# Expert phase: full 128-row transposes of the gathered token rows, with the unused rows of the third slot zeroed

A Trainium2 kernel in raw Bass, reviewed for correctness before it was run.

## The reference

~~~python
import jax, jax.numpy as jnp
from jax import lax
import numpy as np
D_MODEL = 1024
BATCH = 1
SEQ = 512
DEPTH = 1
DEC_BATCH = 1
DEC_SEQ = 2048
PAST_LEN = 128
N_Q_HEADS = 8
N_KV_HEADS = 2
HEAD_DIM = 64
WINDOW = 128
ATTN_BLOCK = 128
GLA_HEADS = 4
GLA_HEAD_K = 64
GLA_HEAD_V = 128
GLA_GATE_RANK = 16
GLA_GATE_NORMALIZER = 16.0
GLA_CHUNK = 16
N_EXPERTS = 16
EXPERT_HIDDEN = 1024
CAPACITY_FACTOR = 2
NORM_EPS = 1e-6
ATTN_Q_WIDTH = N_Q_HEADS * HEAD_DIM
ATTN_KV_WIDTH = N_KV_HEADS * HEAD_DIM
GLA_KEY_WIDTH = GLA_HEADS * GLA_HEAD_K
GLA_VAL_WIDTH = GLA_HEADS * GLA_HEAD_V
IN_SPLITS = (ATTN_Q_WIDTH, ATTN_KV_WIDTH, ATTN_KV_WIDTH, GLA_KEY_WIDTH, GLA_KEY_WIDTH,
             GLA_VAL_WIDTH, GLA_VAL_WIDTH, GLA_GATE_RANK, GLA_GATE_RANK, D_MODEL, D_MODEL)
IN_WIDTH = (ATTN_Q_WIDTH + 2 * ATTN_KV_WIDTH + 2 * GLA_KEY_WIDTH + 2 * GLA_VAL_WIDTH
            + 2 * GLA_GATE_RANK + 2 * D_MODEL)
kernel_name = 'hybrid_swa_gla_ec_encoder'
def rms_norm(x, w):
    xf = x.astype(jnp.float32)
    y = xf * lax.rsqrt(jnp.mean(xf * xf, axis=-1, keepdims=True) + NORM_EPS)
    return (y * w.astype(jnp.float32)).astype(x.dtype)
def split_cols(t):
    out, start = [], 0
    for w in IN_SPLITS:
        out.append(t[..., start:start + w])
        start += w
    return out
def alibi_slopes(n):
    return jnp.asarray([2.0 ** (-8.0 * (h + 1) / n) for h in range(n)], dtype=jnp.float32)
def windowed_gqa(q, k, v, sink):
    B, S = q.shape[0], q.shape[1]
    L = ATTN_BLOCK
    nb = S // L
    G = N_Q_HEADS // N_KV_HEADS
    qb = q.reshape(B, nb, L, N_KV_HEADS, G, HEAD_DIM)
    def band(t):
        tp = jnp.pad(t, ((0, 0), (L, L), (0, 0), (0, 0))).reshape(B, nb + 2, L, N_KV_HEADS, HEAD_DIM)
        return jnp.concatenate([tp[:, :-2], tp[:, 1:-1], tp[:, 2:]], axis=2)
    kw, vw = band(k), band(v)
    s = jnp.einsum('bnqhgd,bnkhd->bnhgqk', qb, kw).astype(jnp.float32) * (HEAD_DIM ** -0.5)
    dist = jnp.arange(L)[:, None] - jnp.arange(3 * L)[None, :] + L
    kpos = jnp.arange(nb)[:, None] * L + jnp.arange(3 * L)[None, :] - L
    valid = (jnp.abs(dist)[None] <= WINDOW) & ((kpos >= 0) & (kpos < S))[:, None, :]
    slopes = alibi_slopes(N_Q_HEADS).reshape(N_KV_HEADS, G)
    s = s - slopes[:, :, None, None] * jnp.abs(dist).astype(jnp.float32)
    s = jnp.where(valid[None, :, None, None], s, -jnp.inf)
    sk = sink.astype(jnp.float32).reshape(N_KV_HEADS, G)[:, :, None]
    m = jnp.maximum(s.max(-1), sk)
    p = jnp.exp(s - m[..., None])
    denom = p.sum(-1) + jnp.exp(sk - m)
    o = jnp.einsum('bnhgqk,bnkhd->bnqhgd', (p / denom[..., None]).astype(v.dtype), vw)
    return o.reshape(B, S, ATTN_Q_WIDTH)
def gla_chunked(q, k, v, log_a, strict):
    B, S, H, K = q.shape
    V = v.shape[-1]
    C = GLA_CHUNK
    n = S // C
    q = q.reshape(B, n, C, H, K)
    k = k.reshape(B, n, C, H, K)
    b = jnp.cumsum(log_a.reshape(B, n, C, H, K), axis=2)
    v = v.reshape(B, n, C, H, V)
    t_idx = jnp.arange(C)
    mask = (t_idx[:, None] > t_idx[None, :]) if strict else (t_idx[:, None] >= t_idx[None, :])
    diff = b[:, :, :, None] - b[:, :, None, :]
    decay = jnp.exp(jnp.where(mask[:, :, None, None], diff, -jnp.inf))
    A = jnp.einsum('bnthk,bnshk,bntshk->bnhts', q, k, decay)
    o_intra = jnp.einsum('bnhts,bnshv->bnthv', A, v)
    b_last = b[:, :, -1]
    kv = jnp.einsum('bnchk,bnchv->bnhkv', k * jnp.exp(b_last[:, :, None] - b), v)
    def step(state, inp):
        dec, upd = inp
        return dec[..., None] * state + upd, state
    _, s_prev = lax.scan(step, jnp.zeros((B, H, K, V), jnp.float32),
                         (jnp.exp(b_last).transpose(1, 0, 2, 3), kv.transpose(1, 0, 2, 3, 4)))
    s_prev = s_prev.transpose(1, 0, 2, 3, 4)
    o_inter = jnp.einsum('bnchk,bnhkv->bnchv', q * jnp.exp(b), s_prev)
    return (o_intra + o_inter).reshape(B, S, H, V)
def token_mixer(h, p, l):
    B, S, _ = h.shape
    f32 = jnp.float32
    (aq, ak, av, gq, gk, gv, gr, glf, glb, ga, gg) = split_cols(h @ p['w_in'][l])
    attn = windowed_gqa(aq.reshape(B, S, N_Q_HEADS, HEAD_DIM), ak.reshape(B, S, N_KV_HEADS, HEAD_DIM),
                        av.reshape(B, S, N_KV_HEADS, HEAD_DIM), p['attn_sink'][l])
    gq = gq.reshape(B, S, GLA_HEADS, GLA_HEAD_K).astype(f32) * (GLA_HEAD_K ** -0.5)
    gk = gk.reshape(B, S, GLA_HEADS, GLA_HEAD_K).astype(f32)
    gv = gv.reshape(B, S, GLA_HEADS, GLA_HEAD_V).astype(f32)
    la_f = jax.nn.log_sigmoid((glf @ p['gla_wa2_fwd'][l] + p['gla_ba_fwd'][l]).astype(f32)) / GLA_GATE_NORMALIZER
    la_b = jax.nn.log_sigmoid((glb @ p['gla_wa2_bwd'][l] + p['gla_ba_bwd'][l]).astype(f32)) / GLA_GATE_NORMALIZER
    la_f = la_f.reshape(B, S, GLA_HEADS, GLA_HEAD_K)
    la_b = la_b.reshape(B, S, GLA_HEADS, GLA_HEAD_K)
    o_f = gla_chunked(gq, gk, gv, la_f, False)
    o_b = gla_chunked(gq[:, ::-1], gk[:, ::-1], gv[:, ::-1], la_b[:, ::-1], True)[:, ::-1]
    o_g = rms_norm(o_f + o_b, p['gla_norm'][l]).astype(h.dtype).reshape(B, S, GLA_VAL_WIDTH) * jax.nn.silu(gr)
    merged = (jax.nn.sigmoid(ga) * (attn @ p['w_branch_attn'][l])
              + jax.nn.sigmoid(gg) * (o_g @ p['w_branch_gla'][l]))
    return merged @ p['w_out'][l]
def expert_choice_ffn(h, w_router, w_gate, w_up, w_down):
    B, S, D = h.shape
    T = B * S
    cap = CAPACITY_FACTOR * T // N_EXPERTS
    xf = h.reshape(T, D)
    aff = jax.nn.softmax((xf @ w_router).astype(jnp.float32), axis=-1)
    g, idx = lax.top_k(aff.T, cap)
    xs = xf[idx]
    hid = jax.nn.silu(jnp.einsum('ecd,edf->ecf', xs, w_gate)) * jnp.einsum('ecd,edf->ecf', xs, w_up)
    ys = jnp.einsum('ecf,efd->ecd', hid, w_down) * g[..., None].astype(h.dtype)
    out = jnp.zeros((T, D), h.dtype).at[idx.reshape(-1)].add(ys.reshape(-1, D))
    return out.reshape(B, S, D)
def encoder_layer(x, c, p, l):
    ada = jax.nn.silu(c) @ p['w_ada'][l] + p['b_ada'][l]
    sh1, sc1, gt1, sh2, sc2, gt2 = jnp.split(ada[:, None, :], 6, axis=-1)
    h = rms_norm(x, p['norm_pre_mix'][l]) * (1 + sc1) + sh1
    x = x + gt1 * rms_norm(token_mixer(h, p, l), p['norm_post_mix'][l])
    h = rms_norm(x, p['norm_pre_ffn'][l]) * (1 + sc2) + sh2
    y = expert_choice_ffn(h, p['w_router'][l], p['w_gate_e'][l], p['w_up_e'][l], p['w_down_e'][l])
    return x + gt2 * rms_norm(y, p['norm_post_ffn'][l])
def setup_inputs(seed: int = 0) -> dict:
    key = jax.random.key(seed)
    ks = jax.random.split(key, 26)
    nrm = jax.random.normal
    D = D_MODEL
    return {
        'x_prompt': nrm(ks[0], (BATCH, SEQ, D), jnp.float32),
        'x_sample': nrm(ks[1], (DEC_BATCH, DEC_SEQ, D), jnp.float32),
        'c_prompt': nrm(ks[2], (BATCH, D), jnp.float32),
        'c_sample': nrm(ks[3], (DEC_BATCH, D), jnp.float32),
        'w_ada': nrm(ks[4], (DEPTH, D, 6 * D), jnp.float32) * (0.5 * D ** -0.5),
        'b_ada': nrm(ks[5], (DEPTH, 6 * D), jnp.float32) * 0.02,
        'norm_pre_mix': 1.0 + 0.05 * nrm(ks[6], (DEPTH, D), jnp.float32),
        'norm_post_mix': 1.0 + 0.05 * nrm(ks[7], (DEPTH, D), jnp.float32),
        'w_in': nrm(ks[8], (DEPTH, D, IN_WIDTH), jnp.float32) * D ** -0.5,
        'attn_sink': nrm(ks[9], (DEPTH, N_Q_HEADS), jnp.float32) * 0.5,
        'gla_wa2_fwd': nrm(ks[10], (DEPTH, GLA_GATE_RANK, GLA_KEY_WIDTH), jnp.float32) * GLA_GATE_RANK ** -0.5,
        'gla_ba_fwd': nrm(ks[11], (DEPTH, GLA_KEY_WIDTH), jnp.float32) * 0.1,
        'gla_wa2_bwd': nrm(ks[12], (DEPTH, GLA_GATE_RANK, GLA_KEY_WIDTH), jnp.float32) * GLA_GATE_RANK ** -0.5,
        'gla_ba_bwd': nrm(ks[13], (DEPTH, GLA_KEY_WIDTH), jnp.float32) * 0.1,
        'gla_norm': 1.0 + 0.05 * nrm(ks[14], (DEPTH, GLA_HEAD_V), jnp.float32),
        'w_branch_attn': nrm(ks[15], (DEPTH, ATTN_Q_WIDTH, D), jnp.float32) * ATTN_Q_WIDTH ** -0.5,
        'w_branch_gla': nrm(ks[16], (DEPTH, GLA_VAL_WIDTH, D), jnp.float32) * GLA_VAL_WIDTH ** -0.5,
        'w_out': nrm(ks[17], (DEPTH, D, D), jnp.float32) * D ** -0.5,
        'norm_pre_ffn': 1.0 + 0.05 * nrm(ks[18], (DEPTH, D), jnp.float32),
        'norm_post_ffn': 1.0 + 0.05 * nrm(ks[19], (DEPTH, D), jnp.float32),
        'w_router': nrm(ks[20], (DEPTH, D, N_EXPERTS), jnp.float32) * D ** -0.5,
        'w_gate_e': nrm(ks[21], (DEPTH, N_EXPERTS, D, EXPERT_HIDDEN), jnp.float32) * D ** -0.5,
        'w_up_e': nrm(ks[22], (DEPTH, N_EXPERTS, D, EXPERT_HIDDEN), jnp.float32) * D ** -0.5,
        'w_down_e': nrm(ks[23], (DEPTH, N_EXPERTS, EXPERT_HIDDEN, D), jnp.float32) * EXPERT_HIDDEN ** -0.5,
    }
def reference(x_prompt, x_sample, c_prompt, c_sample, w_ada, b_ada, norm_pre_mix, norm_post_mix, w_in,
              attn_sink, gla_wa2_fwd, gla_ba_fwd, gla_wa2_bwd, gla_ba_bwd, gla_norm, w_branch_attn,
              w_branch_gla, w_out, norm_pre_ffn, norm_post_ffn, w_router, w_gate_e, w_up_e, w_down_e):
    p = dict(w_ada=w_ada, b_ada=b_ada, norm_pre_mix=norm_pre_mix, norm_post_mix=norm_post_mix, w_in=w_in,
             attn_sink=attn_sink, gla_wa2_fwd=gla_wa2_fwd, gla_ba_fwd=gla_ba_fwd, gla_wa2_bwd=gla_wa2_bwd,
             gla_ba_bwd=gla_ba_bwd, gla_norm=gla_norm, w_branch_attn=w_branch_attn, w_branch_gla=w_branch_gla,
             w_out=w_out, norm_pre_ffn=norm_pre_ffn, norm_post_ffn=norm_post_ffn, w_router=w_router,
             w_gate_e=w_gate_e, w_up_e=w_up_e, w_down_e=w_down_e)
    y_prompt = x_prompt
    for l in range(DEPTH):
        y_prompt = encoder_layer(y_prompt, c_prompt, p, l)
    y_sample = x_sample
    for l in range(DEPTH):
        y_sample = encoder_layer(y_sample, c_sample, p, l)
    return (y_prompt, y_sample)
_drawn_inputs = setup_inputs
def setup_inputs(seed=0):
    import zlib
    import numpy as np
    out = dict(_drawn_inputs(seed))
    spreads = {}
    factors = {'attn_sink': 2.794, 'norm_post_ffn': 3.988}
    for name, (base, spread) in spreads.items():
        noise = np.random.default_rng([zlib.crc32(name.encode()), seed]).standard_normal(out[name].shape)
        drawn = base * np.exp(spread * noise) if base else spread * noise
        out[name] = __import__('jax').numpy.asarray(drawn.astype(out[name].dtype))
    for name, factor in factors.items():
        out[name] = (out[name] * factor).astype(out[name].dtype)
    return out
~~~

## The kernel before

This version passed the check below.

Parts that the change does not touch are left out, as marked.

~~~python
from contextlib import ExitStack
import concourse.bass as bass
from concourse import mybir
from concourse.alu_op_type import AluOpType as ALU
ACT = mybir.ActivationFunctionType
AX = mybir.AxisListType.X
F32 = mybir.dt.float32
F32R = mybir.dt.float32r
BF16 = mybir.dt.bfloat16
I32 = mybir.dt.int32
U32 = mybir.dt.uint32
P = 128
D = 1024
KD = D // P
N_PROMPT, N_SAMPLE = 512, 2048
T = N_PROMPT + N_SAMPLE
BLK = 512
NB = T // BLK
TPB = BLK // P
NT = T // P
EPS = 1e-6
N_Q_HEADS, HEAD_DIM = 8, 64
ATTN_Q, ATTN_KV = 512, 128
GLA_K, GLA_V, RANK = 256, 512, 16
C_AQ, C_AK, C_AV = 0, 512, 640
C_GQ, C_GK, C_GV, C_GR = 768, 1024, 1280, 1792
C_GL, C_GA, C_GG = 2304, 2336, 3360
N_EXP, HID = 16, 1024
CAP_P, CAP_S = 2 * N_PROMPT // N_EXP, 2 * N_SAMPLE // N_EXP
CAP = CAP_P + CAP_S
WCH = 2048
# ... lines 32 to 47 left out
class Mem:
# ... lines 49 to 54 left out
    def sb(self, name, shape, dt=F32):
        return self.stack.enter_context(self.nc.sbuf_tensor(f"{self.name}_{name}", shape, dt))
    def ps(self, name, shape, dt=F32):
        return self.stack.enter_context(self.nc.psum_tensor(f"{self.name}_{name}", shape, dt))
    def sem(self, name):
        self.sems.append(self.stack.enter_context(self.nc.semaphore(f"{self.name}_{name}")))
# ... lines 61 to 71 left out
def constants(nc, K):
    K.ident = K.sb("ident", [P, P])
    K.a1 = K.sb("a1", [P, NB, KD])
    K.b1 = K.sb("b1", [P, NB, KD])
# ... lines 76 to 86 left out
def phase_front(nc, K, I, S):
    CW, NCH = 256, 2 * D // 256
    with Mem(nc, "front") as M:
# ... lines 90 to 110 left out
        with nc.Block() as block:
# ... lines 112 to 128 left out
            def _(pool):
                pool.memset(K.ident[:], 0.0).then_inc(s_id, 1)
                pool.memset(K.neghalf[:], -0.5)
                pool.memset(cS[:], 0.0)
                pool.memset(eye[:], 0.0).then_inc(s_id, 1)
                pool.wait_ge(s_id, 2)
                pool.affine_select(out=K.ident[:], in_=K.ident[:], compare_op=ALU.not_equal, fill=1.0,
                                   base=0, pattern=[[-1, P]], channel_multiplier=1).then_inc(s_id, 1)
                pool.affine_select(out=eye[:], in_=eye[:], compare_op=ALU.not_equal, fill=1.0,
# ... lines 138 to 164 left out
            def _(pe):
# ... lines 166 to 177 left out
                def turn(k):
# ... lines 179 to 182 left out
                    for t in range(TPB):
                        ins = pe.transpose(bank[k][:, t * P:(t + 1) * P], x[:, t, k * P:(k + 1) * P], K.ident[:])
                    ins.then_inc(s_t, 1)
                pe.wait_ge(s_silu, 1)
# ... lines 187 to 229 left out
CHUNKS = ["kv", "q01", "q23", "l", "gq", "gk", "gv0", "gv1", "gr01", "gr23"]
BLOCK_UNITS = [("k", 0, 0), ("v", 0, 0), ("q", 0, 1), ("vt", 0, None), ("q", 1, 1), ("q", 2, 2), ("q", 3, 2), ("l", 0, 3),
# ... lines 232 to 234 left out
NU = len(BLOCK_UNITS)
ACT_KINDS = ("k", "v", "vt", "q", "gq", "gk", "gv")
N_ACT = sum(kind in ACT_KINDS for kind, _i, _c in BLOCK_UNITS)
TURNS = {4: 0, 11: 1, 15: 2, 18: 3}
SQUARES = {1: 0, 7: 1, 10: 2, 16: 3}
NORMS = {2: 0, 8: 1, 13: 2, 17: 3}
EVICTS = {5: 0, 12: 1, 16: 2, 19: 3}
N_ADA = 16
ADA = {j: n for n, j in enumerate([j for j, u in enumerate(BLOCK_UNITS) if u[0] not in ("la", "vt")][2:N_ADA + 2])}
# ... lines 244 to 269 left out
def phase_proj_attn(nc, K, I, S):
    NH, KV, HD, W = N_Q_HEADS, 2, HEAD_DIM, 3 * P
    G = NH // KV
    FAR = -1e30
    NX = NT * G
    NCH = len(CHUNKS)
    BANKS, RING = 3, 3
    MID, END = attention_plan()
    ORDER, UNIT_NO = unit_order()
    CW = 256
    with Mem(nc, "pa") as M:
# ... lines 281 to 355 left out
        with nc.Block() as block:
# ... lines 357 to 753 left out
            def _(pe):
# ... lines 755 to 784 left out
                def turn(x):
# ... lines 786 to 789 left out
                    for n in range(KV):
                        for j in range(hi - lo):
                            ins = pe.transpose(p_t[n][:, j * P:(j + 1) * P], pr[:, x % 2, n, at + j * P:at + (j + 1) * P], K.ident[:])
                    ins.then_inc(s_t, 1)
                def pv(t):
# ... lines 795 to 811 left out
                def turn_x(i, half):
# ... lines 813 to 815 left out
                    for k in range(4 * half, 4 * half + 4):
                        ins = pe.transpose(pu[n % BANKS][:, k % 4 * P:(k % 4 + 1) * P], x[:, i % 2, k * P:(k + 1) * P], K.ident[:])
                    ins.then_inc(s_unit, 1)
                def ada_rows(i):
# ... lines 820 to 829 left out
                for b in range(NB):
                    for j, (kind, i, c) in enumerate(BLOCK_UNITS):
# ... lines 832 to 842 left out
                        elif kind == "vt":
                            pe.wait_ge(s_evac, evac_no(b, 1))
                            for t in range(TPB):
                                mm = pe.transpose(bank[:, t * P:(t + 1) * P], vT[:, t * P:(t + 1) * P], K.ident[:])
                        elif kind == "l":
                            s, m = c % 2, 2 * RANK
# ... lines 849 to 887 left out
def phase_gla(nc, K, I, S):
    HV, NLEV = GLA_V // 4, 7
    SB_, SF, KF = NLEV, NLEV + 1, NLEV
    DIRECT = 2
    NG = NLEV - DIRECT
    NBW = NT - 2
    BACK = [t for t in range(NT - 1, 0, -1) if t != N_PROMPT // P]
    N_U = 16 * NB
    FIRST_U, PER = 20, 3
    WB, RING, SG = 3, 3, 4
    with Mem(nc, "gla") as M:
        L = M.sb("L", [P, 2, 4, P + 1])
        B = M.sb("B", [P, 2, 4, P + 1])
# ... lines 901 to 904 left out
        X = M.sb("X", [P, 2, 2, NLEV + 2, 2, P])
        dec = M.sb("dec", [P, 2, 4])
        A = M.sb("A", [P, 2, 2, 2, P])
# ... lines 908 to 931 left out
        PAIRS = (NG + 1) // 2
        DVE_LEVELS = 6
# ... lines 934 to 999 left out
        with nc.Block() as block:
# ... lines 1001 to 1417 left out
            def _(pe):
# ... lines 1419 to 1428 left out
                def b_turn(n):
                    pe.wait_ge(b_k, n + 1)
                    wait(pe, b_te, n)
                    for c in range(2):
                        ins = pe.transpose(p_k[:, c], X[:, n % 2, 1, SB_, c], K.ident[:])
                    ins.then_inc(b_t, 1)
                unit(0)
# ... lines 1436 to 1450 left out
                def turn_out(t):
                    pe.wait_ge(f_on, t + 1)
                    wait(pe, f_og, t)
                    for h in range(4):
                        ins = pe.transpose(p_f[:, h], on[:, t % 2, h], K.ident[:])
                    ins.then_inc(f_t, 1)
                def levels(t, n):
# ... lines 1458 to 1479 left out
                def turn_keys(t):
                    wait(pe, f_kte, t)
                    wait(pe, f_S, t)
                    for c in range(2):
                        ins = pe.transpose(p_k[:, c], X[:, t % 2, 1, KF, c], K.ident[:])
                    ins.then_inc(f_kt, 1)
                def state_product(t):
# ... lines 1487 to 1531 left out
def phase_mix(nc, K, I, S):
    NM, NUB = 12, 24
    BANKS, RAW, WB = 5, 3, 3
    LAST = NB - 1
    with Mem(nc, "mix") as M:
# ... lines 1537 to 1595 left out
        with nc.Block() as block:
# ... lines 1597 to 1898 left out
            def _(pe):
                def turn_x1(b, t):
                    n = b * TPB + t
                    pe.wait_ge(s_x1, n + 1)
                    for i in range(2):
                        wait(pe, s_te, 2 * n - 1 + i)
                        for k in range(4 * i, 4 * i + 4):
                            ins = pe.transpose(p_x[i][:, k % 4], mix[:, t, k * P:(k + 1) * P], K.ident[:])
                        ins.then_inc(s_t, 1)
                def logits(b, t):
# ... lines 1909 to 1965 left out
def phase_route(nc, K, I, S):
    GE = 2 * N_EXP
    PT = N_PROMPT // P
    STEPS = 15
    NZ = 4
    with Mem(nc, "route") as M:
# ... lines 1972 to 1995 left out
        with nc.Block() as block:
# ... lines 1997 to 2004 left out
            def _(pool):
                pool.memset(zero[:], 0.0).then_inc(s_z, 1)
                pool.memset(ones[:], 1.0)
                pool.memset(tri[:], 1.0)
                pool.memset(cap[:, 0:N_EXP], float(CAP_P))
                pool.memset(cap[:, N_EXP:GE], float(CAP_S))
                pool.memset(seg[:], 1.0).then_inc(s_o, 1)
# ... lines 2012 to 2074 left out
                def compare3():
                    def f(ts, cs, n):
                        g = cs.start // N_EXP
                        return dve.tensor_tensor(ge3[:, ts], aff[:, ts].unsqueeze(2).broadcast_to([P, n, 3, N_EXP]),
                                                 cand[:, g].bitcast(F32).unsqueeze(1).broadcast_to([P, n, 3, N_EXP]), ALU.is_ge)
                    return both(f)
                def both_groups(x):
                    return x[:].rearrange("p (g e) -> p g e", g=2).unsqueeze(2).broadcast_to([P, 2, 3, N_EXP])
                for n in range(STEPS):
                    compare3().then_inc(s_ge, 1)
                    link(dve.tensor_scalar(bits[:], bits[:], 2, None, ALU.logical_shift_right))
                    dve.wait_ge(s_cnt, n + 1)
                    link(dve.tensor_tensor(keep[:], p_3[:], both_groups(cap), ALU.is_ge))
                    for i in range(3):
                        link(dve.copy_predicated(thr[:], keep[:, :, i], cand[:, :, i]))
                    link(dve.tensor_tensor(cand[:], thr[:].unsqueeze(2).broadcast_to([P, 2, 3, N_EXP]), bits[:], ALU.bitwise_or))
                compare(ge, thr, ALU.is_gt)
                compare(eq, thr, ALU.is_equal).then_inc(s_ge, 1)
                dve.wait_ge(s_cnt, STEPS + 1)
                link(dve.tensor_tensor(need[:], cap[:], p_c[:], ALU.subtract))
                def ranks(n):
                    dve.wait_ge(s_cnt, STEPS + 2 + n)
                    link(dve.tensor_copy(tot[:], p_t[:].rearrange("p t e -> p e t")))
                    link(dve.tensor_tensor_scan(run[:].rearrange("p e t -> p (e t)"), seg[:].rearrange("p e t -> p (e t)"),
                                                tot[:].rearrange("p e t -> p (e t)"), 0.0, ALU.mult, ALU.add))
                    link(dve.tensor_tensor(run[:], run[:], tot[:], ALU.subtract))
                    link(dve.tensor_tensor(rank[:], p_w[:], run[:].rearrange("p e t -> p t e"), ALU.add))
                ranks(0)
                def within(ts, cs, n):
                    return dve.tensor_tensor(sel[:, ts], rank[:, ts], need[:, cs].unsqueeze(1).broadcast_to([P, n, N_EXP]),
                                             ALU.is_lt)
                link(both(within))
                link(dve.tensor_tensor(sel[:], sel[:], eq[:], ALU.mult))
                link(dve.tensor_tensor(sel[:], sel[:], ge[:], ALU.add))
                dve.tensor_copy(ge[:], sel[:]).then_inc(s_ge, 1)
                ranks(1)
                link(dve.scalar_tensor_tensor(out=rank[:], in0=rank[:], scalar=1.0, in1=sel[:], op0=ALU.add, op1=ALU.mult))
                link(dve.tensor_scalar(K.pos[:], rank[:], -1.0, None, ALU.add))
                for n in range(2):
                    dve.tensor_copy(K.vals[:, :, :, n], tok[:, n].unsqueeze(2).broadcast_to([P, NT, N_EXP]))
                src = aff
                for n in range(3):
                    link(dve.tensor_copy(K.vals[:, :, :, 2 + n], src[:]))
                    if n < 2:
                        link(dve.tensor_copy(part[:], K.vals[:, :, :, 2 + n]))
                        link(dve.tensor_tensor(rest[:], src[:], part[:], ALU.subtract))
                        src = rest
N_KEPT = 12
def final_memory(nc, K):
    K.x1 = K.sb("x1", [P, N_KEPT, D])
    K.s_x1 = K.sem("x1_kept")
    K.s_gate2 = K.sem("gate2_kept")
def phase_experts(nc, K, I, S):
    NM, NF = 12, HID // P
    ROWS = [P, P, CAP_P]
    AT = [0, P, 2 * P]
    with Mem(nc, "moe") as M:
        w_raw = M.sb("w_raw", [P, 2, WCH])
        w_hi, w_lo = M.sb("w_hi", [P, 2, WCH], F32R), M.sb("w_lo", [P, 2, WCH], F32R)
        xs = M.sb("xs", [P, 3, D])
        h2 = M.sb("h2", [P, KD, CAP])
        x_hi, x_lo = M.sb("x_hi", [P, KD, CAP], F32R), M.sb("x_lo", [P, KD, CAP], F32R)
        sg, hd = M.sb("sg", [P, 2, CAP]), M.sb("hd", [P, 2, CAP])
        h_hi, h_lo = M.sb("h_hi", [P, NF, CAP + CAP_P], F32R), M.sb("h_lo", [P, NF, CAP_S], F32R)
        ys = M.sb("ys", [P, 3, D])
        yp = M.sb("yp", [CAP_P, 512])
        oh = M.sb("oh", [P, NT, CAP_S], BF16)
        lst = M.sb("lst", [P, 3, 5])
        lf = M.sb("lf", [P, 3, 2])
        idx, gv = M.sb("idx", [P, 3], U32), M.sb("gv", [P, 3])
        ig, isc = M.sb("ig", [P, 3], U32), M.sb("isc", [P, 3], U32)
        g_now = M.sb("g_now", [P, 3])
        pg = [M.ps(f"pg{i}", [P, 512]) for i in range(4)]
        pd = [M.ps(f"pd{i}", [P, 512]) for i in range(3)]
        pr = M.ps("pr", [P, 3, 5])
        s_w, s_whi, s_wlo = [M.sem(f"w_loaded{i}") for i in range(2)], M.sem("w_hi"), M.sem("w_lo")
        s_oh, s_ls, s_lc, s_ix = M.sem("one_hot"), M.sem("list_sums"), M.sem("list_step"), M.sem("list_made")
        s_ic, s_g, s_t = M.sem("idx_copied"), M.sem("gathered"), M.sem("rows_turned")
        s_h2, s_xhi, s_xlo = M.sem("h2_made"), M.sem("x_hi"), M.sem("x_lo")
        s_u, s_sg, s_t1, s_hd = M.sem("unit_done"), M.sem("sigmoid"), M.sem("silu"), M.sem("hidden")
        s_hhi, s_hlo, s_d, s_de = M.sem("hidden_hi"), M.sem("hidden_lo"), M.sem("down_done"), M.sem("down_read")
        s_c = M.sem("down_first_half")
        s_yl, s_yp = M.sem("prompt_low"), M.sem("prompt_sum")
        s_sic, s_sc, s_gn = M.sem("scatter_idx"), M.sem("scattered"), M.sem("g_now")
        def chunk_done(eng, e, m):
            if m < 8:
                wait(eng, s_u, e * 16 + 2 * m + 2)
            elif m % 2 == 0:
                wait(eng, s_c, e * 2 + (m - 8) // 2 + 1)
            else:
                wait(eng, s_d, e * 6 + (m - 9) // 2 * 3 + 3)
        def is_exp(e, n):
            return isinstance(e, int) and e == n
        with nc.Block() as block:
            @block.sync
            def _(sp):
                gate = I["w_gate_e"][0].rearrange("e (k p) n -> e p k n", p=P)
                up = I["w_up_e"][0].rearrange("e (k p) n -> e p k n", p=P)
                down = I["w_down_e"][0].rearrange("e (k p) n -> e p k n", p=P)
                def body(e):
                    for m in range(NM):
                        wait(sp, s_wlo, e * NM + m - 1)
                        if m < 8:
                            src = (gate, up)[m % 2][e, :, :, m // 2 * 256:m // 2 * 256 + 256]
                            dst = w_raw[:, m % 2].rearrange("p (k n) -> p k n", n=256)
                        else:
                            h, g = (m - 8) // 2, m % 2
                            src = down[e, :, 4 * g:4 * g + 4, h * 512:h * 512 + 512]
                            dst = w_raw[:, m % 2].rearrange("p (k n) -> p k n", n=512)
                        sp.dma_start(dst, src).then_inc(s_w[m % 2], 16)
                        if is_exp(e, N_EXP - 1) and m < N_KEPT:
                            sp.dma_start(K.x1[:, m], S["x1"][m * P:(m + 1) * P, :]).then_inc(K.s_x1, 16)
                    if is_exp(e, 0):
                        sp.dma_start(K.gate1[:].rearrange("p g d -> p (g d)"), S["gate2"]).then_inc(K.s_gate2, 16)
                peeled(sp, N_EXP, body)
            @block.gpsimd
            def _(pool):
                def gather(e):
                    if not is_exp(e, 0):
                        wait(pool, s_sc, (e - 1) * 48)
                        held(pool, K)
                        pool.tensor_copy(isc[:], ig[:]).then_inc(s_sic, 1)
                        wait(pool, s_sic, e)
                    pool.wait_ge(s_ix, e + 1)
                    held(pool, K)
                    pool.tensor_copy(ig[:], idx[:]).then_inc(s_ic, 1)
                    pool.wait_ge(s_ic, e + 1)
                    wait(pool, s_t, e * KD)
                    for r in range(3):
                        held(pool, K)
                        pool.indirect_dma_start(out=xs[0:ROWS[r], r], out_offset=None, in_=S["xn"],
                                                in_offset=bass.IndirectOffsetOnAxis(ap=ig[0:ROWS[r], r:r + 1], axis=0))\
                            .then_inc(s_g, 16)
                def scatter(e):
                    if is_exp(e, N_EXP - 1):
                        pool.wait_ge(s_sc, e * 48)
                        pool.tensor_copy(isc[:], ig[:]).then_inc(s_sic, 1)
                    pool.wait_ge(s_sic, e + 1)
                    for r in range(3):
                        pool.wait_ge(s_de, e * 6 + 3 + r + 1)
                        held(pool, K)
                        pool.indirect_dma_start(out=S["y"], out_offset=bass.IndirectOffsetOnAxis(ap=isc[0:ROWS[r], r:r + 1], axis=0),
                                                in_=ys[0:ROWS[r], r], in_offset=None, compute_op=ALU.add).then_inc(s_sc, 16)
                def body(e):
                    if is_exp(e, 0):
                        gather(0)
                    if not is_exp(e, N_EXP - 1):
                        gather(e + 1)
                    scatter(e)
                peeled(pool, N_EXP, body)
                pool.wait_ge(s_sc, 48 * N_EXP)
            @block.scalar
            def _(act):
                def split(e, m):
                    if m >= 2:
                        chunk_done(act, e, m - 2)
                    else:
                        chunk_done(act, e - 1, NM + m - 2)
                    act.wait_ge(s_w[m % 2], (e * (NM // 2) + m // 2) * 16 + 16)
                    act.copy(w_hi[:, m % 2], w_raw[:, m % 2]).then_inc(s_whi, 1)
                def x_split(e):
                    chunk_done(act, e - 1, 7)
                    for k in range(KD):
                        act.wait_ge(s_h2, e * KD + k + 1)
                        act.copy(x_hi[:, k], h2[:, k]).then_inc(s_xhi, 1)
                def body(e):
                    if is_exp(e, 0):
                        split(0, 0)
                        x_split(0)
                    act.wait_ge(s_ix, e + 1)
                    wait(act, s_de, e * 6)
                    act.copy(g_now[:], gv[:]).then_inc(s_gn, 1)
                    for m in range(NM):
                        if m + 1 < NM:
                            split(e, m + 1)
                        elif not is_exp(e, N_EXP - 1):
                            split(e + 1, 0)
                        if m < 8:
                            for i in range(2):
                                f = e * NF + m // 2 * 2 + i
                                if m % 2 == 0:
                                    act.wait_ge(s_u, e * 16 + 2 * m + i + 1)
                                    wait(act, s_hd, f - 1)
                                    act.activation(sg[:, i], pg[i][:, 0:CAP], ACT.Sigmoid).then_inc(s_sg, 1)
                                else:
                                    act.wait_ge(s_hd, f + 1)
                                    wait(act, s_d, e * 6)
                                    act.copy(h_hi[:, m // 2 * 2 + i, 0:CAP], hd[:, i]).then_inc(s_hhi, 1)
                        elif m % 2 == 1:
                            for r in range(3):
                                h = (m - 8) // 2
                                act.wait_ge(s_gn, e + 1)
                                act.wait_ge(s_d, e * 6 + h * 3 + r + 1)
                                wait(act, s_sc, e * 48)
                                if r == 2:
                                    act.copy(yp[:], pd[2][CAP_P:2 * CAP_P, :]).then_inc(s_yl, 1)
                                    act.wait_ge(s_yp, e * 2 + h + 1)
                                src = yp[:] if r == 2 else pd[r][:]
                                act.activation(ys[0:ROWS[r], r, h * 512:(h + 1) * 512], src, ACT.Copy,
                                               scale=g_now[0:ROWS[r], r:r + 1])\
                                    .then_inc(s_de, 1)
                        if m == 10 and not is_exp(e, N_EXP - 1):
                            x_split(e + 1)
                peeled(act, N_EXP, body)
            @block.vector
            def _(dve):
                def split(e, m):
                    dve.wait_ge(s_whi, e * NM + m + 1)
                    dve.tensor_tensor(w_lo[:, m % 2], w_raw[:, m % 2], w_hi[:, m % 2].bitcast(F32),
                                      ALU.subtract).then_inc(s_wlo, 1)
                def one_hot(e, tiles):
                    wait(dve, s_ls, e)
                    for t in tiles:
                        n = CAP_P if t < N_PROMPT // P else CAP_S
                        ins = dve.tensor_scalar(oh[:, t, 0:n], K.place[:, 0:n],
                                                K.pos[:, t, bass.ds(e, 1)], None, ALU.is_equal)
                    ins.then_inc(s_oh, 1)
                def make_list(e):
                    dve.wait_ge(s_ls, e + 1)
                    dve.tensor_copy(lst[:, 0:2], pr[:, 0:2])
                    dve.tensor_copy(lst[0:CAP_P, 2], pr[0:CAP_P, 2]).then_inc(s_lc, 1)
                    dve.wait_ge(s_lc, 2 * e + 2)
                    dve.tensor_tensor(lf[:, :, 0], lst[:, :, 0], lst[:, :, 1], ALU.add)
                    dve.tensor_tensor(lf[:, :, 1], lst[:, :, 2], lst[:, :, 3], ALU.add).then_inc(s_lc, 1)
                    dve.wait_ge(s_lc, 2 * e + 3)
                    wait(dve, s_ic, e)
                    wait(dve, s_gn, e)
                    dve.tensor_copy(idx[:], lf[:, :, 0])
                    dve.tensor_tensor(gv[:], lf[:, :, 1], lst[:, :, 4], ALU.add).then_inc(s_ix, 1)
                def rows(e, k):
                    dve.wait_ge(s_t, e * KD + k + 1)
                    wait(dve, s_xlo, e * KD - KD + k + 1)
                    dve.tensor_scalar(h2[:, k, 0:CAP_S], pg[k % 4][:, 0:CAP_S], K.a2[:, 1, k:k + 1], K.b2[:, 1, k:k + 1],
                                      ALU.mult, ALU.add)
                    dve.tensor_scalar(h2[:, k, CAP_S:CAP], pg[k % 4][:, CAP_S:CAP], K.a2[:, 0, k:k + 1], K.b2[:, 0, k:k + 1],
                                      ALU.mult, ALU.add).then_inc(s_h2, 1)
                def x_split(e):
                    for k in range(KD):
                        dve.wait_ge(s_xhi, e * KD + k + 1)
                        dve.tensor_tensor(x_lo[:, k], h2[:, k], x_hi[:, k].bitcast(F32), ALU.subtract).then_inc(s_xlo, 1)
                dve.memset(lst[:], 0.0).then_inc(s_lc, 1)
                dve.wait_ge(s_lc, 1)
                def body(e):
                    more = not is_exp(e, N_EXP - 1)
                    if is_exp(e, 0):
                        one_hot(0, range(0, 10))
                        one_hot(0, range(10, NT))
                        make_list(0)
                        split(0, 0)
                        for k in range(KD):
                            rows(0, k)
                        x_split(0)
                    for m in range(NM):
                        if m + 1 < NM:
                            split(e, m + 1)
                        elif more:
                            split(e + 1, 0)
                        if m < 8 and m % 2 == 1:
                            for i in range(2):
                                f = e * NF + m // 2 * 2 + i
                                dve.wait_ge(s_sg, f + 1)
                                wait(dve, s_hlo, f - 1)
                                dve.tensor_tensor(sg[:, i], sg[:, i], pg[i][:, 0:CAP], ALU.mult).then_inc(s_t1, 1)
                                dve.wait_ge(s_t1, f + 1)
                                dve.wait_ge(s_u, e * 16 + 2 * m + i + 1)
                                dve.tensor_tensor(hd[:, i], sg[:, i], pg[2 + i][:, 0:CAP], ALU.mult).then_inc(s_hd, 1)
                            for i in range(2):
                                f = e * NF + m // 2 * 2 + i
                                dve.wait_ge(s_hhi, f + 1)
                                n = m // 2 * 2 + i
                                dve.tensor_tensor(h_lo[:, n], hd[:, i, 0:CAP_S], h_hi[:, n, 0:CAP_S].bitcast(F32), ALU.subtract)
                                dve.tensor_tensor(h_hi[:, n, CAP:CAP + CAP_P], hd[:, i, CAP_S:CAP],
                                                  h_hi[:, n, CAP_S:CAP].bitcast(F32), ALU.subtract).then_inc(s_hlo, 1)
                        if more:
                            if m in (0, 2):
                                one_hot(e + 1, range(10) if m == 0 else range(10, NT))
                            elif m == 4:
                                make_list(e + 1)
                            elif m in (8, 9):
                                for k in range(4):
                                    rows(e + 1, (m - 8) * 4 + k)
                            elif m == 10:
                                x_split(e + 1)
                        if m in (9, 11):
                            n = e * 2 + (m - 9) // 2
                            dve.wait_ge(s_yl, n + 1)
                            dve.tensor_tensor(yp[:], yp[:], pd[2][0:CAP_P, :], ALU.add).then_inc(s_yp, 1)
                peeled(dve, N_EXP, body)
            @block.tensor
            def _(pe):
                def sums(e):
                    pe.wait_ge(s_oh, 2 * e + 2)
                    wait(pe, s_ix, e)
                    tiles = range(N_PROMPT // P, NT)
                    for r in range(2):
                        for t in tiles:
                            pe.matmul(pr[:, r], oh[:, t, r * P:(r + 1) * P], K.vals[:, t, bass.ds(e, 1), :].rearrange("p a n -> p (a n)"),
                                      start=t == tiles[0], stop=t == tiles[-1])
                    for t in range(N_PROMPT // P):
                        ins = pe.matmul(pr[0:CAP_P, 2], oh[:, t, 0:CAP_P], K.vals[:, t, bass.ds(e, 1), :].rearrange("p a n -> p (a n)"),
                                        start=t == 0, stop=t == N_PROMPT // P - 1)
                    ins.then_inc(s_ls, 1)
                def turn(e, ks):
                    pe.wait_ge(s_g, e * 48 + 48)
                    for k in ks:
                        if k < 4:
                            wait(pe, s_hd, e * NF)
                        else:
                            pe.wait_ge(s_h2, e * KD + k - 3)
                        for r in range(3):
                            ins = pe.transpose(pg[k % 4][:, AT[r]:AT[r] + ROWS[r]], xs[0:ROWS[r], r, k * P:(k + 1) * P],
                                               K.ident[0:ROWS[r], 0:ROWS[r]])
                        ins.then_inc(s_t, 1)
                def body(e):
                    if is_exp(e, 0):
                        sums(0)
                        turn(0, range(KD))
                    for m in range(NM):
                        s = m % 2
                        pe.wait_ge(s_wlo, e * NM + m + 1)
                        if m < 8:
                            for i in range(2):
                                f = m // 2 * 2 + i
                                bank = pg[2 * (m % 2) + i]
                                if f >= 2:
                                    pe.wait_ge(s_t1 if m % 2 == 0 else s_hd, e * NF + f - 1)
                                for k in range(KD):
                                    if m == 0:
                                        pe.wait_ge(s_xlo, e * KD + k + 1)
                                    ws = slice(k * 256 + i * P, k * 256 + (i + 1) * P)
                                    mm = product3(pe, bank[:, 0:CAP], w_hi[:, s, ws], w_lo[:, s, ws], x_hi[:, k], x_lo[:, k],
                                                  k == 0, k == KD - 1)
                                mm.then_inc(s_u, 1)
                            if m == 3 and not is_exp(e, N_EXP - 1):
                                sums(e + 1)
                        else:
                            h, g = (m - 8) // 2, m % 2
                            for r in range(3):
                                if g == 0:
                                    wait(pe, s_de, e * 6 + h * 3 + r - 2)
                                rs = slice(AT[r], AT[r] + ROWS[r])
                                for k in range(4):
                                    f = 4 * g + k
                                    if h == 0:
                                        pe.wait_ge(s_hlo, e * NF + f + 1)
                                    ws = slice(k * 512, (k + 1) * 512)
                                    if r == 2:
                                        both = h_hi[:, f, CAP_S:CAP + CAP_P]
                                        pe.matmul(pd[2][:], both, w_hi[:, s, ws], start=f == 0, stop=False)
                                        mm = pe.matmul(pd[2][:], both, w_lo[:, s, ws], start=False, stop=f == NF - 1)
                                    else:
                                        mm = product3(pe, pd[r][:], h_hi[:, f, rs], h_lo[:, f, rs],
                                                      w_hi[:, s, ws], w_lo[:, s, ws], f == 0, f == NF - 1)
                                if g == 1:
                                    mm.then_inc(s_d, 1)
                            if g == 0:
                                mm.then_inc(s_c, 1)
                            if m in (8, 9) and not is_exp(e, N_EXP - 1):
                                turn(e + 1, range((m - 8) * 4, (m - 8) * 4 + 4))
                peeled(pe, N_EXP, body)
def phase_final(nc, K, I, S, outs):
    NY, NO = 6, 4
    with Mem(nc, "fin") as M:
        y, x1, o = M.sb("y", [P, NY, D]), M.sb("x1", [P, NT - N_KEPT, D]), M.sb("o", [P, NO, D])
        junk = M.sb("junk", [P, NO, D], BF16)
        ss, r = M.sb("ss", [P, NT]), M.sb("r", [P, NT])
        s_st = [M.sem(f"stored{i}") for i in range(NO)]
        s_q, s_v, s_r, s_m, s_o = M.sem("squares"), M.sem("mean"), M.sem("rstd"), M.sem("normed"), M.sem("made")
        s_y, s_x = [M.sem(f"y_loaded{i}") for i in range(NY)], M.sem("x1_loaded")
        with nc.Block() as block:
            @block.sync
            def _(sp):
                for t in range(NT):
                    wait(sp, s_m, t - NY + 1)
                    sp.dma_start(y[:, t % NY], S["y"][t * P:(t + 1) * P, :]).then_inc(s_y[t % NY], 16)
            @block.scalar
            def _(act):
                for t in range(NT):
                    if t < NT - N_KEPT:
                        n = N_KEPT + t
                        act.dma_start(x1[:, t], S["x1"][n * P:(n + 1) * P, :]).then_inc(s_x, 16)
                    act.wait_ge(s_y[t % NY], 16 * (t // NY + 1))
                    wait(act, s_q, t - NO + 1)
                    act.activation(junk[:, t % NO], y[:, t % NY], ACT.Square, accum_out=ss[:, t:t + 1]).then_inc(s_q, 1)
            def store(pool, t):
                n = N_PROMPT // P
                dst = outs[0][0, t * P:(t + 1) * P, :] if t < n else outs[1][0, (t - n) * P:(t - n + 1) * P, :]
                pool.wait_ge(s_o, t + 1)
                pool.dma_start(dst, o[:, t % NO]).then_inc(s_st[t % NO], 16)
            @block.gpsimd
            def _(pool):
                for t in range(NT):
                    pool.wait_ge(s_q, t + 1)
                    pool.tensor_scalar(r[:, t:t + 1], ss[:, t:t + 1], 1.0 / D, EPS, ALU.mult, ALU.add).then_inc(s_v, 1)
                    pool.wait_ge(s_v, t + 1)
                    pool.tensor_tensor(r[:, t:t + 1], r[:, t:t + 1], K.neghalf[:, 0:1], ALU.pow).then_inc(s_r, 1)
                    if t >= 2:
                        store(pool, t - 2)
                store(pool, NT - 2)
# ... lines 2474 to 2492 left out
def encoder_layer(nc, *args):
    I = dict(zip(_INS, args))
    outs = args[len(_INS):]
    def scratch(name, shape):
        return nc.dram_tensor(f"scratch_{name}", shape, F32, kind="Internal").ap()
    S = {name: scratch(name, shape) for name, shape in (
# ... lines 2499 to 2514 left out
_INS = ['x_prompt', 'x_sample', 'c_prompt', 'c_sample', 'w_ada', 'b_ada', 'norm_pre_mix', 'norm_post_mix', 'w_in',
        'attn_sink', 'gla_wa2_fwd', 'gla_ba_fwd', 'gla_wa2_bwd', 'gla_ba_bwd', 'gla_norm', 'w_branch_attn',
        'w_branch_gla', 'w_out', 'norm_pre_ffn', 'norm_post_ffn', 'w_router', 'w_gate_e', 'w_up_e', 'w_down_e']
_OUTS = [((1, 512, 1024), 'float32'), ((1, 2048, 1024), 'float32')]
def kernel(**inputs):
# ... lines 2520 to 2525 left out
    for name in _INS:
        a = _np.ascontiguousarray(inputs[name])
        arrays[f"in_{name}_dram"] = a
        args.append(nc.dram_tensor(f"in_{name}_dram", a.shape, _mybir.dt.from_np(a.dtype), kind="ExternalInput").ap())
    for i, (shape, dtype) in enumerate(_OUTS):
        dt = _mybir.dt.from_np(_np.dtype(dtype))
        args.append(nc.dram_tensor(f"out_{i}_dram", shape, dt, kind="ExternalOutput").ap())
# ... lines 2533 to 2536 left out
~~~

## The change

Each expert gathers 320 token rows into `xs`: two slots of 128 rows and a third of 64. The change makes all three transposes the same full 128 by 128 shape, instead of giving the third a shorter input and a 64 by 64 corner of the identity. GpSimd zeroes the 64 unused rows of the third slot once, before the expert loop. The new semaphore `s_rest` tells TensorE that those rows are ready, and the extra output columns fall in a part of the PSUM bank that nobody reads.

~~~diff
--- before.py
+++ after.py
@@ -2153,8 +2153,9 @@
         s_h2, s_xhi, s_xlo = M.sem("h2_made"), M.sem("x_hi"), M.sem("x_lo")
         s_u, s_sg, s_t1, s_hd = M.sem("unit_done"), M.sem("sigmoid"), M.sem("silu"), M.sem("hidden")
         s_hhi, s_hlo, s_d, s_de = M.sem("hidden_hi"), M.sem("hidden_lo"), M.sem("down_done"), M.sem("down_read")
         s_c = M.sem("down_first_half")
+        s_rest = M.sem("unused_rows_zero")
         s_yl, s_yp = M.sem("prompt_low"), M.sem("prompt_sum")
         s_sic, s_sc, s_gn = M.sem("scatter_idx"), M.sem("scattered"), M.sem("g_now")
         def chunk_done(eng, e, m):
             if m < 8:
@@ -2214,8 +2215,10 @@
                         pool.wait_ge(s_de, e * 6 + 3 + r + 1)
                         held(pool, K)
                         pool.indirect_dma_start(out=S["y"], out_offset=bass.IndirectOffsetOnAxis(ap=isc[0:ROWS[r], r:r + 1], axis=0),
                                                 in_=ys[0:ROWS[r], r], in_offset=None, compute_op=ALU.add).then_inc(s_sc, 16)
+                pool.memset(xs[CAP_P:P, 2], 0.0).then_inc(s_rest, 1)
+                pool.wait_ge(s_rest, 1)
                 def body(e):
                     if is_exp(e, 0):
                         gather(0)
                     if not is_exp(e, N_EXP - 1):
@@ -2381,14 +2384,14 @@
                             wait(pe, s_hd, e * NF)
                         else:
                             pe.wait_ge(s_h2, e * KD + k - 3)
                         for r in range(3):
-                            ins = pe.transpose(pg[k % 4][:, AT[r]:AT[r] + ROWS[r]], xs[0:ROWS[r], r, k * P:(k + 1) * P],
-                                               K.ident[0:ROWS[r], 0:ROWS[r]])
+                            ins = pe.transpose(pg[k % 4][:, AT[r]:AT[r] + P], xs[:, r, k * P:(k + 1) * P], K.ident[:])
                         ins.then_inc(s_t, 1)
                 def body(e):
                     if is_exp(e, 0):
                         sums(0)
+                        pe.wait_ge(s_rest, 1)
                         turn(0, range(KD))
                     for m in range(NM):
                         s = m % 2
                         pe.wait_ge(s_wlo, e * NM + m + 1)
~~~

## The check

The check is the build for the chip, then a run in the instruction-level simulator with its race detector on. The run must end, and the outputs must be finite and agree with the reference within bounds. The ways it can end:

A. it passes
B. a data race: two accesses to the same memory (SBUF, PSUM or DRAM) that nothing orders, a PSUM bank conflict among them
C. a semaphore race: a wait that different increments can meet, or an increment or clear that is not ordered with a wait and can change what the wait sees
D. deadlock or hang: instructions wait on each other for ever, whether the build finds the cycle, the simulator stops, or the run times out
E. NaN or inf turns up in an output or on the way
F. wrong values: finite, but they differ from the reference by more than the check allows
G. a read of memory that was never written or still holds another tile's data, or an access out of bounds
H. the build refuses the kernel: no space, an operand or instruction that the hardware rules do not allow, or a check of the builder such as low-precision accumulation
I. the chip stops the program with an error

## The review, before the run

**Uninitialised rows, the least trusted place.** The third transpose now reads `xs[:, 2, ...]` on all 128 partitions, while the gather writes only `xs[0:ROWS[r], r]`, that is partitions 0 to 63. Partitions 64 to 127 would be left unwritten in this phase without `pool.memset(xs[CAP_P:P, 2], 0.0)`.
- That view is [64, 1024] fp32. It covers every slice `k * P:(k + 1) * P` for k = 0..7.
- Slots 0 and 1 are gathered in full, 128 rows each.
- No other instruction writes partitions 64 to 127 of slot 2, so one memset serves all 16 experts.

**Order of memset and transposes.** The memset increments `s_rest` on completion. TensorE executes `pe.wait_ge(s_rest, 1)` after `sums(0)` and before `turn(0, range(KD))`. Every later `turn(e + 1, ...)` comes after that wait in TensorE's own stream, so the loop needs no further wait.

**Order of memset and gathers.** They touch disjoint partitions of slot 2. Even for a detector that tracks the slot coarsely, `pool.wait_ge(s_rest, 1)` precedes the first gather in the same queue.

**Start of the phase.** The memset has no wait in front of it, so it relies on the boundary with the routing phase. The existing `dve.memset(lst[:], 0.0)` and the first weight DMA rely on the same boundary. The scatters accumulate into `S["y"]` with no wait in this phase for its zeroing, so that zeroing must already be finished on entry.

**Reuse of xs.** The gather of expert e waits for `s_t` at `e * KD`, which is all eight transposed groups of expert e - 1. The increment stays on the third transpose of each k, so there are still 8 per expert. The wait for `s_g` at `e * 48 + 48` still matches three DMAs of 16.

**PSUM extents.** `AT[2] + P` is 256 + 128 = 384 fp32 columns, inside the 512-column bank. The new columns 320 to 383 are read by nobody: `rows` reads 0:256 and 256:320, and the gate and up products write and read `0:CAP` = 0:320.

**Bank hand-over.** The same four banks are written under the same waits, `s_hd` at `e * NF` for k < 4 and `s_h2` at `e * KD + k - 3` for k >= 4. A wider write adds no new pair of engines on a bank.

**Accumulate bits.** The PSUM Partial Sum Buffer page of the Trainium skill says that a starting matmul clears the bits of the bank on the quadrants it writes, and leaves the data. The transpose output spans 128 partitions both before and after, so the cleared region is unchanged. The three transposes of one bank do not accumulate on each other, and the next product opens with `k == 0` as its start.

**Semaphore counts.** `s_rest` receives one increment, outside the expert loop. Its two waits, one on GpSimd and one on TensorE, both ask for 1. The memset depends on nothing, so no cycle can form. The phase now holds 29 semaphores of its own.

**Shapes and legality.**
- Output [128, 128], input [128, 128] and `K.ident[:]` [128, 128] have the form used in the earlier phases.
- The memset starts at partition 64, covers 64 partitions and touches only SBUF, so GpSimd may run it.
- No SBUF or PSUM allocation changes.

**Numerics.** Columns 256 to 319 hold the same 64 gathered rows, and the added contraction rows are zeros against identity zeros. Columns 320 to 383 become zero and go no further. Gather and scatter row counts are unchanged.

**Peeling.** The TensorE wait sits under `is_exp(e, 0)`, next to `sums(0)` and the first `turn`, so it runs exactly where those run.

Chances: A 94%, B 2%, C 1%, D 0.5%, E 0.5%, F 0.5%, G 0.5%, H 1%, I 0%.
Forecast: A.

## The result

The version passed the check. It also gave the right result on a Trainium2 chip.

## An earlier try

An earlier version of this change failed with a data race:

~~~text
RaceCondition: Serialization hazard (Pool instruction with Q7 core 0 writing SBUF partitions 64-79 then Pool instruction with Q7 core 4 writing SBUF partitions 64-79): the earlier instruction is Pool instruction #688 and engine Pool is only synchronized with Pool instructions through #687 when the current instruction issues; two Q7 cores both reading, or both writing, the same 16 SBUF partitions at the same time can corrupt data and hang the Pool engine (seen on trn2 hardware). Make the Pool engine wait for the earlier instruction's completion before it issues the current one.
Earlier instruction:
I-22526 :  PL Memset out=[dt.float32@moe_xs_set+198656:[[3072, 64], [1, 1024]]] mode=Const constant=0  update:S[moe_unused_rows_zero]++1
Current instruction:
I-22529 :  PL TensorCopy out=[dt.uint32@moe_ig_set:[[3, 128], [1, 3]]] in=[dt.uint32@moe_idx_set:[[3, 128], [1, 3]]]  update:S[moe_idx_copied]++1
~~~

From that version to this one:

~~~diff
--- before.py
+++ after.py
@@ -2211,18 +2211,19 @@
                         pool.wait_ge(s_sc, e * 48)
                         pool.tensor_copy(isc[:], ig[:]).then_inc(s_sic, 1)
                     pool.wait_ge(s_sic, e + 1)
                     for r in range(3):
                         pool.wait_ge(s_de, e * 6 + 3 + r + 1)
                         held(pool, K)
                         pool.indirect_dma_start(out=S["y"], out_offset=bass.IndirectOffsetOnAxis(ap=isc[0:ROWS[r], r:r + 1], axis=0),
                                                 in_=ys[0:ROWS[r], r], in_offset=None, compute_op=ALU.add).then_inc(s_sc, 16)
                 pool.memset(xs[CAP_P:P, 2], 0.0).then_inc(s_rest, 1)
+                pool.wait_ge(s_rest, 1)
                 def body(e):
                     if is_exp(e, 0):
                         gather(0)
                     if not is_exp(e, N_EXP - 1):
                         gather(e + 1)
                     scatter(e)
                 peeled(pool, N_EXP, body)
                 pool.wait_ge(s_sc, 48 * N_EXP)
             @block.scalar
~~~

## Which parts matter

Each of these was run through the same check:

- the change without its part at lines 2218 to 2218 (from `def body(e):`) of the kernel before: deadlocked ("DeadlockException: Deadlock detected! / simulate(): machine quiescent with 29 timeline(s) still parked — deadlock: /   core 0 I-22391: parked on SemWait { wait: SyncWait { sync_type: semaphore, id: 145, ant_name: Some("moe_w_lo"), wait_mode: sem_ge_imm, wait_value: Some(2), wait_reg: None }, receive_overhead_ns: 0 }")
- the change without its part at lines 2391 to 2391 (from `turn(0, range(KD))`) of the kernel before: passed the check

## Why

**The memset and the next Pool instruction.** This is the place that broke. The earlier try had `pool.memset(xs[CAP_P:P, 2], 0.0).then_inc(s_rest, 1)` and no Pool wait, and it failed with a serialization hazard between that memset and `pool.tensor_copy(ig[:], idx[:])` in `gather`. The one line shown between that version and this one is `pool.wait_ge(s_rest, 1)`, so that line decides.

The two instructions share no bytes. The tool text gives the memset's start as element 198656 of `xs`, which is 64 * 3072 + 2048: partition 64, third slot, 64 partitions. The copy writes `ig` on all 128 partitions. The message puts Q7 core 0 on partitions 64-79 in the memset and core 4 on the same partitions in the copy. An instruction that starts at partition 64 is therefore divided among the cores differently from one that starts at 0.

Program order in the Pool queue does not close this. The Trainium skill's page "GPSIMD Engine Reference" says that a core goes on to the next Pool instruction while other cores may still be writing.

The wait that stood between the two in the failing version, `pool.wait_ge(s_ix, e + 1)`, does not help. `s_ix` comes from `make_list`, which follows `sums(0)`, and neither depends on the memset. What `held` does is left out above.

**Memset before the transposes.** TensorE reads all 128 partitions of slot 2 in `xs[:, r, k * P:(k + 1) * P]`. Leaving out `pe.wait_ge(s_rest, 1)` still passed, so in this version that line is redundant. The order comes through another chain. Pool waits on `s_rest`, then issues the gathers, which increment `s_g`; `turn` begins with `pe.wait_ge(s_g, e * 48 + 48)`. No transpose can start before the memset has finished. In the earlier try, which lacked the Pool wait, the TensorE wait was the one wait on the memset's own semaphore.

**The memset as a signal.** Without the memset and its Pool wait the run deadlocked, because nothing then increments `s_rest`.
- In TensorE's code the order is `sums(0)`, `pe.wait_ge(s_rest, 1)`, `turn(0, range(KD))`, so no transpose runs.
- In VectorE's code `split(0, 0)` comes after `make_list(0)` and gives one increment of `s_wlo`. `rows(0, k)` follows and waits for `s_t` from those transposes. `split(e, m + 1)`, the second increment, comes after that.
- The sync engine's `wait(sp, s_wlo, e * NM + m - 1)` asks for 2 at e = 0, m = 3. This fits the printed wait on `moe_w_lo` for value 2.

So the printed waiter is a downstream one. The root is an increment that does not exist, not a cycle.

**Contents and extents.** The memset covers 64 rows by 1024 columns, which is every k slice. The gather writes only `xs[0:ROWS[r], r]`, so the zeros stay for all experts. The third output ends at column 256 + 128 = 384 of 512. `rows` reads up to `CAP` = 320, so columns 320 to 383 are read by nobody.

**Not settled.** The run without the memset stopped before any transpose of this phase. Whether unzeroed rows would have failed as an unwritten read, or spread NaN into columns 256 to 319, is not run. Leaving out both waits together is not run either.

## On a chip

This version also gave the right result on a Trainium2 chip, but a simulator pass alone does not fix how the Q7 cores interleave there. The hazard message itself says that two cores writing the same 16 partitions at the same time can corrupt data and hang the Pool engine, as seen on trn2 hardware. With the Pool wait in the code, that pair no longer overlaps.

## The review in hindsight

The forecast was right. The extents carried it: the memset covers every slice the wider transposes read, and the new columns stop at 384 where `rows` reads to 320. The `s_rest` count of one increment against waits for 1 also held.

There is a gap in the reasoning about the line that mattered. The review wrote: "Even for a detector that tracks the slot coarsely, `pool.wait_ge(s_rest, 1)` precedes the first gather in the same queue." That treats the wait as spare protection for bytes of `xs`. The wait is required for a different pair: the memset from partition 64 and `pool.tensor_copy(ig[:], idx[:])` from partition 0, which share partitions but no bytes. Comparing the start partitions of the two neighbouring Pool instructions, 64 and 0, would have pointed at this pair; that they divide differently among the cores is known here from the tool message.

The review also gave the order of memset and transposes to `pe.wait_ge(s_rest, 1)`. That wait does order them, but the run without that line passed; the chain through the Pool wait and `s_g` already orders them, and the review had quoted both of its links.

## What to carry to other kernels

When a GpSimd instruction that starts at a partition other than 0 is added, look at the GpSimd instructions before and after it even if they touch other tensors. If, in it and one of those, different Q7 cores both read or both write the same 16 partitions, Pool must wait for the first one's completion before it issues the second. Then trace which later waits already follow from that one: here the wait on TensorE added nothing. If the producer of a semaphore is taken out, the deadlock message may name a different semaphore further down the chain.
